# A change to a kernel

A Trainium2 kernel in raw Bass. Each change is traced through the code before it is run; then its result is given, and at the end why.

## The inputs

From the reference program:

~~~python
D_MODEL = 1024
BATCH = 1
SEQ = 512
DEPTH = 2
CHUNK = 64
D_FF = 2816
SSD_WIDTH = D_MODEL // 2
SSD_HEAD_DIM = 64
SSD_HEADS = SSD_WIDTH // SSD_HEAD_DIM
SSD_GROUPS = 2
SSD_STATE = 64
SSD_CONV = 4
SSD_CONV_DIM = SSD_WIDTH + 2 * SSD_GROUPS * SSD_STATE
HG_WIDTH = D_MODEL - SSD_WIDTH
HG_HEADS = 8
HG_VAL_HEAD = HG_WIDTH // HG_HEADS
HG_KEY_HEAD = 64
HG_KEY_DIM = HG_HEADS * HG_KEY_HEAD
HG_CHUNK = 16
D_MIX = SSD_WIDTH + HG_WIDTH
D_PROJ = SSD_WIDTH + SSD_CONV_DIM + SSD_HEADS + 2 * HG_KEY_DIM + 2 * HG_WIDTH
NORM_EPS = 1e-6
kernel_name = "hymba_ssd_hgrn2_macaron_trunk"
_drawn_inputs = setup_inputs
def setup_inputs(seed: int = 0) -> dict:
    key = jax.random.key(seed)
    ks = jax.random.split(key, 24)
    f32 = jnp.float32
    def nrm(k, shape, fan_in):
        return jax.random.normal(k, shape, f32) * (fan_in ** -0.5)
    def gain(k, shape):
        return 1.0 + 0.05 * jax.random.normal(k, shape, f32)
    u = jax.random.uniform(ks[11], (DEPTH, SSD_HEADS), f32)
    dt0 = jnp.exp(u * (jnp.log(0.1) - jnp.log(0.001)) + jnp.log(0.001))
    dt_bias = dt0 + jnp.log(-jnp.expm1(-dt0))
    return {
        "x": jax.random.normal(ks[0], (BATCH, SEQ, D_MODEL), f32),
        "ffn1_norm": gain(ks[1], (DEPTH, D_MODEL)),
        "ffn1_w_gate": nrm(ks[2], (DEPTH, D_MODEL, D_FF), D_MODEL),
        "ffn1_w_up": nrm(ks[3], (DEPTH, D_MODEL, D_FF), D_MODEL),
        "ffn1_w_down": nrm(ks[4], (DEPTH, D_FF, D_MODEL), D_FF),
        "mix_norm": gain(ks[5], (DEPTH, D_MODEL)),
        "w_in": nrm(ks[6], (DEPTH, D_MODEL, D_PROJ), D_MODEL),
        "ssd_conv_w": nrm(ks[7], (DEPTH, SSD_CONV, SSD_CONV_DIM), SSD_CONV),
        "ssd_conv_b": 0.02 * jax.random.normal(ks[8], (DEPTH, SSD_CONV_DIM), f32),
        "ssd_dt_bias": dt_bias,
        "ssd_a_log": jnp.log(jax.random.uniform(ks[9], (DEPTH, SSD_HEADS), f32, 1.0, 16.0)),
        "ssd_d": gain(ks[10], (DEPTH, SSD_HEADS)),
        "ssd_norm_w": gain(ks[12], (DEPTH, SSD_WIDTH)),
        "hg_lb_logits": 0.5 * jax.random.normal(ks[13], (DEPTH, HG_KEY_DIM), f32),
        "hg_norm_w": gain(ks[14], (DEPTH, HG_VAL_HEAD)),
        "w_out": nrm(ks[15], (DEPTH, D_MIX, D_MODEL), D_MIX),
        "ffn2_norm": gain(ks[16], (DEPTH, D_MODEL)),
        "ffn2_w_gate": nrm(ks[17], (DEPTH, D_MODEL, D_FF), D_MODEL),
        "ffn2_w_up": nrm(ks[18], (DEPTH, D_MODEL, D_FF), D_MODEL),
        "ffn2_w_down": nrm(ks[19], (DEPTH, D_FF, D_MODEL), D_FF),
        "final_norm": gain(ks[20], (D_MODEL,)),
    }
def setup_inputs(seed=0):
    import zlib
    import numpy as np
    out = dict(_drawn_inputs(seed))
    spreads = {}
    factors = {'ssd_conv_b': 2.851}
    for name, (base, spread) in spreads.items():
        noise = np.random.default_rng([zlib.crc32(name.encode()), seed]).standard_normal(out[name].shape)
        drawn = base * np.exp(spread * noise) if base else spread * noise
        out[name] = __import__('jax').numpy.asarray(drawn.astype(out[name].dtype))
    for name, factor in factors.items():
        out[name] = (out[name] * factor).astype(out[name].dtype)
    return out
~~~

## The kernel

This version passes the check below. Parts that the changes do not touch are left out, as marked.

~~~python
import numpy as np
import concourse.bass as bass
from concourse import mybir
from concourse.alu_op_type import AluOpType as ALU
from contextlib import ExitStack
F32 = mybir.dt.float32
F32R = mybir.dt.float32r
I32 = mybir.dt.int32
ACT = mybir.ActivationFunctionType
AX = mybir.AxisListType
P = 128
DEPTH = 2
T = 512
TC = T // P
D = 1024
KD = D // P
FF = 2816
NJ = FF // P
SSD_W = 512
GN = 128
NP = 4
# ... lines 22 to 28 left out
NS = 4
BW = KD * P
UP_BLOCKS = 2 * NJ
DN_PIECES = [(0, 8), (8, 15), (15, 22)]
DN_BLOCKS = KD * len(DN_PIECES)
PROJ = ([("f", 0), ("f", 1), ("f", 2), ("f", 3), ("q", 0)]
# ... lines 35 to 57 left out
W = FFN2 + UP_BLOCKS + DN_BLOCKS
assert W % NS == 0 and MIX0 % NS == 0 and FFN2 % NS == 0
LAST_BLOCK = {n: MIX0 + i for i, (n, _, _) in enumerate(PBLOCKS)}
VALUES0 = MIX0 + PBLOCKS.index((-1, 0, 2))
assert VALUES0 + VALUES - 1 == LAST_BLOCK[-1]
WN = 0
CW = WN + 3 * KD
CB = CW + 6 * 4
SN = CB + 6
DC = SN + NP
HN = DC + NP
DTB = HN + 1
ALOG = DTB + 1
NIN = ALOG + 1
LB = NIN
OLB = LB + NP
# ... lines 74 to 85 stand in the diff
        self.sem, self.per, self.first = sem, per, before + credit + 1
    def upto(self, l, k):
        return l * self.per + (k + self.first)
class Steps:
    def __init__(self, eng, sem):
        self.eng, self.sem, self.base, self.n = eng, sem, 0, 0
    def did(self, ins):
        ins.then_inc(self.sem, 1)
# ... lines 94 to 100 stand in the diff
            return at.enter_context(nc.sbuf_tensor(name, shape, dt))
        def ev(name, per=0, before=0, credit=0):
            return Event(ctx.enter_context(nc.semaphore(name)), per, before, credit)
        par = sb("par", [P, NCOL])
        par_all = sb("par_all", [P, DEPTH, NCOL])
# ... lines 106 to 111 stand in the diff
        rg = sb("rg", [P, TC])
        rt2 = sb("rt2", [P, 2, TC], F32R)
        rg2 = sb("rg2", [P, 2, TC], F32R)
        ntn = sb("ntn", [P, 2, TC * 8])
        headsum = sb("headsum", [P, NP * 8])
        ones = sb("ones", [P, 1])
        pick2 = sb("pick2", [40, 8], F32R)
        ROW = 4 * T
        pad = sb("pad", [P, -((nc.sbuf_base + 31) // 32 * 32) % ROW // 4])
        assert nc.sbuf_base % ROW == 0, nc.sbuf_base
        hhi = sb("hhi", [P, KD, T], F32R)
        hlo = sb("hlo", [P, KD, T], F32R)
# ... lines 124 to 126 left out
        arena = sb("arena", [P, REGION // 4])
        raw = sb("raw", [P, NS, BW])
        whi = sb("whi", [P, NS, BW], F32R)
        wlo = sb("wlo", [P, NS, BW], F32R)
        x = sb("x", [P, KD, T])
        r = sb("r", [P, T])
        acbs = sb("acbs", [40, T], F32R)
        acc = sb("acc", [P, T])
        sq = sb("sq", [P, T])
        g2 = sb("g2", [P, 2, T])
        u2 = sb("u2", [P, 2, T])
        ident = sb("ident", [P, P])
        identr = sb("identr", [P, P], F32R)
        causal = sb("causal", [P, P])
        keep16 = sb("keep16", [P, T])
        def place(name, shape, kib, dt=F32, start=0):
            assert start + kib * 1024 + 4 * int(np.prod(shape[1:])) <= REGION, name
            return nc.alloc_sbuf_tensor_at(name, shape, dt, offset=base + start + int(kib * 1024))
# ... lines 145 to 150 stand in the diff
        cbm = place("cbm", [P, 2, TC, P], 12)
        acb = place("acb", [8, T], 16)
        dts = place("dts", [P, 2, TC, 8], 18)
        wend = place("wend", [P, TC, 8], 18.5)
        xr = place("xr", [P, T + 3], 19)
        th = place("th", [P, 2, T], 23.25)
        def put(name, shape, kib, dt=F32):
            return place(name, shape, kib, dt, S0)
# ... lines 159 to 161 left out
        e1 = [put(f"e1_{i}", [P, T], kib) for i, kib in enumerate((12, 50))]
        e2 = [put(f"e2_{i}", [P, T], kib) for i, kib in enumerate((14, 52))]
        e4 = [put(f"e4_{i}", [P, T], kib) for i, kib in enumerate((16, 54))]
        kdt = put("kdt", [P, TC, P], 20)
        w1 = [put(f"w1_{i}", [P, T], kib) for i, kib in enumerate((18, 56))]
        w2 = [place("w2_0", [P, T], 21.25), put("w2_1", [P, T], 58)]
# ... lines 168 to 170 left out
        e3 = [put(f"e3_{i}", [P, T], kib) for i, kib in enumerate((42, 60))]
# ... lines 172 to 195 left out
        olo = [put(f"olo{p}", [P, T], kib, F32R) for p, kib in enumerate((40, 2, 60, 58))]
        eh = u2
        ps = ctx.enter_context(nc.psum_tensor("ps", [P, 8, T], F32))
        def bank(i):
            return ps[:, i, :]
# ... lines 201 to 221 stand in the diff
        x_sum = ev("x_sum", 3 * KD, KD)
        norm_sum = ev("norm_sum", 3)
        norm_rms = ev("norm_rms", 3)
        norm_spread = ev("norm_spread", 3)
        g_out = ev("g_out", 2 * NJ, credit=2)
        u_out = ev("u_out", 2 * NJ, credit=2)
        silu_g = ev("silu_g", 2 * NJ)
        hid = ev("hid", 2 * NJ)
        hid_high = ev("hid_high", 2 * NJ)
        hid_low = ev("hid_low", 2 * NJ)
        dve_step = ctx.enter_context(nc.semaphore("dve_step"))
        proj_out = ev("proj_out", NPROJ, credit=3)
        tanh = ev("tanh", len(TANHS))
        tanh_used = ev("tanh_used", len(TANHS), credit=2)
# ... lines 236 to 299 left out
        ssd_low = ev("ssd_low", NP)
        out_turned = ev("out_turned")
        out_act = ev("out_act")
        out_dve = ev("out_dve")
# ... lines 304 to 317 stand in the diff
                    sp.dma_start(dst, src).then_inc(full[q].sem, 16)
                def ffn(wb, up, dn, i0):
                    with sp.Fori(0, UP_BLOCKS // NS - i0) as i:
                        for q in range(NS):
                            load(wb + NS * i0 + NS * i + q, q, raw[:, q, :], up[l, NS * i + q])
                    for m in range(KD):
                        for s, (j0, j1) in enumerate(DN_PIECES):
                            w = wb + UP_BLOCKS + 3 * m + s
                            load(w, w % NS, raw[:, w % NS, 0:(j1 - j0) * P], dn[l, m, :, j0 * P:j1 * P])
                ffn(0, up1, dn1, 1)
                for i, (n, k0, k1) in enumerate(PBLOCKS):
                    w = MIX0 + i
                    if n == AT["dt", 0]:
                        load(w, w % NS, raw[:, w % NS, :].rearrange("p (k m) -> p k m", k=KD)[:, :, 0:8],
                             dtw[l])
                    elif n < 0:
                        load(w, w % NS, raw[:, w % NS, :], mix[l, mix_row(n, k0)])
                    else:
                        load(w, w % NS, raw[:, w % NS, 0:(k1 - k0) * P],
                             mix[l, mix_row(n), :, k0 * P:k1 * P])
                for m in range(KD):
                    w = OUT0 + m
                    load(w, w % NS, raw[:, w % NS, :], mix[l, MIX_ROWS + m])
# ... lines 341 to 353 stand in the diff
                ins.then_inc(consts.sem, 1)
                pool.wait_ge(consts.sem, n)
            made(pool.memset(ident[:], 0.0), 1)
            made(pool.affine_select(out=ident[:], in_=ident[:], compare_op=ALU.not_equal, fill=1.0, base=0,
# ... lines 358 to 360 left out
            made(pool.affine_select(out=causal[:], in_=causal[:], compare_op=ALU.is_ge, fill=0.0, base=0,
                                    pattern=[[1, P]], channel_multiplier=-1), 5)
            made(pool.memset(keep16[:], 1.0), 6)
            made(pool.memset(keep16[:, 0:T:CH], 0.0), 7)
# ... lines 365 to 394 stand in the diff
                    act.wait_ge(full[q].sem, 16 * ((w - q) // NS + l * (W // NS)) + 16)
                    act.wait_ge(blk.sem, blk.upto(l, w - NS))
                    act.activation(whi[:, q, :], raw[:, q, :], ACT.Copy).then_inc(high.sem, 1)
                def hi_i(wb, i, q):
                    act.wait_ge(full[q].sem, 16 * (wb // NS + 1) + 16 * i + l * (16 * W // NS))
                    act.wait_ge(blk.sem, blk.upto(l, wb + q - NS) + NS * i)
                    act.activation(whi[:, q, :], raw[:, q, :], ACT.Copy).then_inc(high.sem, 1)
                def ffn(c, wb, k0, gain0):
                    def hidden(i, first):
                        for jj in range(2):
                            k = NJ * c + jj
                            if first:
                                hi_i(wb + NS, i, 2 * jj)
                            act.wait_ge(g_out.sem, g_out.upto(l, k) + 2 * i)
                            act.activation(g2[:, jj, :], g2[:, jj, :], ACT.Silu).then_inc(silu_g.sem, 1)
                            if not first:
                                hi_i(wb + NS, i, 2 * jj)
                            act.wait_ge(hid.sem, hid.upto(l, k) + 2 * i)
                            act.activation(ahi[:, 2 * i + jj, :], u2[:, jj, :], ACT.Copy).then_inc(hid_high.sem, 1)
                            hi_i(wb + NS, i, 2 * jj + 1)
                    hidden(0, True)
                    with act.Fori(1, NJ // 2) as i:
# ... lines 417 to 423 left out
                act.wait_ge(par_set.sem, par_set.upto(l, 0))
                ffn(0, 0, 0, WN)
                def ready(e, k=0):
                    act.wait_ge(e.sem, e.upto(l, k))
# ... lines 428 to 435 left out
                def conv_start(t, n):
                    i = {"B": CONV_B, "C": CONV_C}.get(t, t)
                    ready(proj_out, n)
                    do(conv_first, conv_src(t), xr[:, 0:T], ACT.Identity,
                       scale=par[:, CW + 4 * i:CW + 4 * i + 1], bias=par[:, CB + i:CB + i + 1])
# ... lines 441 to 469 left out
                def ssd_exps(p):
# ... lines 471 to 478 left out
                    for h in range(2):
                        k = 2 * p + h
                        for c in range(TC):
                            do(seg, lm[:, h, c * P:(c + 1) * P], in_tiles(bank(4 + h))[:, c, :], ACT.Relu,
                               scale=-1.0, bias=dts[:, 1, c, k:k + 1])
# ... lines 484 to 516 left out
                for n, (kind, pr) in enumerate(PROJ):
# ... lines 518 to 567 left out
                    if n == AT["z", 0]:
                        ready(to_end)
                        do(to_end_exp, wend[:], wend[:], ACT.Exp)
                    if kind == "xs":
                        conv_start(pr, n)
                        conv_tanh(pr)
                    if kind == "z":
# ... lines 575 to 580 left out
                    if kind == "g" and pr:
# ... lines 582 to 587 left out
                ssd_hi(2)
                ssd_hi(3)
                for m in range(KD):
                    hi(OUT0 + m + NS)
# ... lines 592 to 602 stand in the diff
            did, settle = own.did, own.settle
            tt, ts, stt = dve.tensor_tensor, dve.tensor_scalar, dve.scalar_tensor_tensor
            def rsqrt(e, rms, parts, src, scale):
                n, dst = src.shape[1], rms[:]
                ms, tmp = ntn[:, 0, 0:n], ntn[:, 1, 0:n]
                did(ts(ms, src, scale, EPS, ALU.mult, ALU.add))
                settle()
                did(ts(dst.bitcast(I32), ms.bitcast(I32), -0.5, MAGIC, ALU.mult, ALU.add))
                for step in range(3):
                    settle()
                    did(stt(tmp, dst, -0.5, dst, ALU.mult, ALU.mult))
                    settle()
                    did(tt(tmp, tmp, ms, ALU.mult))
                    settle()
                    ins = stt(dst, tmp, 1.5, dst, ALU.add, ALU.mult)
# ... lines 618 to 623 left out
                settle()
                did(dve.tensor_copy(parts[:, 0, :], dst))
                settle()
                tt(parts[:, 1, :], dst, parts[:, 0, :].bitcast(F32), ALU.subtract).then_inc(e.sem, 1)
            def residual(l, k, gain, update):
# ... lines 629 to 638 stand in the diff
                else:
                    dve.wait_ge(x_sum.sem, x_sum.upto(l, k - 1))
                    tt(acc[:], acc[:], sq[:], ALU.add).then_inc(x_sum.sem, 1)
            def norm(l, ph):
                dve.wait_ge(norm_sum.sem, norm_sum.upto(l, ph))
                rsqrt(norm_rms, rt, rt2, bank(NORM)[:, 0:TC], 1.0 / D)
            def norm_copy(l, ph):
                dve.wait_ge(norm_spread.sem, norm_spread.upto(l, ph))
                did(dve.tensor_copy(r[:], bank(NORM)))
# ... lines 648 to 698 stand in the diff
                    dve.wait_ge(e.sem, e.upto(l, k))
                def made(e, ins):
                    ins.then_inc(e.sem, 1)
                def alone():
                    settle()
# ... lines 704 to 709 stand in the diff
                    alone()
                    with dve.Fori(0, NJ // 2) as i:
                        for jj in range(2):
                            k = NJ * c + jj
                            dve.wait_ge(blk.sem, blk.upto(l, wb + 2 * jj) + NS * i)
                            made(g_out, tt(g2[:, jj, :], bank(jj), r[:], ALU.mult))
                            dve.wait_ge(blk.sem, blk.upto(l, wb + 2 * jj + 1) + NS * i)
                            made(u_out, tt(u2[:, jj, :], bank(2 + jj), r[:], ALU.mult))
                            dve.wait_ge(u_out.sem, u_out.upto(l, k) + 2 * i)
                            dve.wait_ge(silu_g.sem, silu_g.upto(l, k) + 2 * i)
                            made(hid, tt(u2[:, jj, :], g2[:, jj, :], u2[:, jj, :], ALU.mult))
# ... lines 721 to 726 stand in the diff
                            return stt(x[:, m, :], bank(DOWN + m % 2), 0.5, x[:, m, :], ALU.mult, ALU.add)
                        residual(l, k0 + m, col(gain0 + m), down)
                ffn(0, 0, 0, WN)
                norm(l, 1)
                def evac(n):
                    kind, p = PROJ[n]
                    ready(blk, LAST_BLOCK[n])
                    src = bank(n % 3)
                    if kind == "f":
                        made(proj_out, tt(g2[:, p % 2, :], src, r[:], ALU.mult))
                    elif kind == "dt":
                        made(proj_out, tt(dtb[:], src[0:8, :], r[0:8, :], ALU.mult))
                    elif kind in ("B", "C", "xs"):
                        made(proj_out, tt(xr[:, 3:T + 3], src, r[:], ALU.mult))
                    else:
                        before = [t for t in TANHS[:TANHS.index((kind, p))] if t[0] != "cv"]
                        if before:
                            ready(tanh_used, TANHS.index(before[-1]))
                        made(proj_out, stt(g2[:, 0, :], src, 0.5, r[:], ALU.mult, ALU.mult))
                def silu(kind, half, dst, e=None):
                    i = TANHS.index(kind)
                    ready(tanh, i)
                    made(tanh_used, stt(dst, th[:, i % 2, :], 1.0, half, ALU.add, ALU.mult))
# ... lines 750 to 817 left out
                def hg_tables():
# ... lines 819 to 821 left out
                    def products(dst, decays, firsts):
                        did(dve.tensor_tensor_scan(dst, decays, firsts, 0.0, ALU.mult, ALU.add))
# ... lines 824 to 1067 left out
                ssd_norm(2)
                ssd_norm(3)
                ssd_lo(2)
                ssd_lo(3)
# ... lines 1072 to 1078 stand in the diff
            own.base, own.n = ahead + DEPTH * DVE_STEPS, 0
# ... lines 1080 to 1102 stand in the diff
                mm(dst, whi[:, q, s], mh, start=start, stop=False)
                mm(dst, whi[:, q, s], ml, start=False, stop=False)
                return mm(dst, wlo[:, q, s], mh, start=False, stop=stop)
            def norm_products(l, ph):
                pe.wait_ge(x_sum.sem, x_sum.upto(l, KD * ph - 1))
                for c in range(TC):
                    last = mm(bank(NORM)[:, c:c + 1], acc[:, c * P:(c + 1) * P], ones[:, 0:1],
                              start=True, stop=True)
                last.then_inc(norm_sum.sem, 1)
            def spread(e, dst, parts):
                for c in range(TC):
                    for part in range(2):
                        last = mm(dst[:, c * P:(c + 1) * P], parts[:, part, c:c + 1].to_broadcast([P, P]), identr[:],
                                  start=part == 0, stop=part == 1)
                last.then_inc(e.sem, 1)
            def norm_spreads(l, ph):
                pe.wait_ge(norm_rms.sem, norm_rms.upto(l, ph))
                spread(norm_spread, bank(NORM), rt2)
            def h_tile(k):
                return hhi[:, k, :], hlo[:, k, :]
            with pe.Fori(0, DEPTH) as l:
                def ready(e, k=0):
                    pe.wait_ge(e.sem, e.upto(l, k))
                def norm_steps(ph, n, k):
                    if n == 0 and k in (0, KD - 1):
                        ready(x_low, KD * ph - KD + (KD - 2 if k == 0 else KD - 1))
                    if (n, k) == (0, 5):
                        norm_products(l, ph)
                    if (n, k) == (1, 3):
                        norm_spreads(l, ph)
                def ffn(c, wb):
                    ph = 2 * c
                    def begin(i, q):
                        jj, kind = q // 2, q % 2
# ... lines 1137 to 1142 stand in the diff
                        for step in range(KD + NS - 1):
# ... lines 1144 to 1150 stand in the diff
                                    last = tile_products(q, k)
                                if k == KD - 1:
                                    last.then_inc(blk.sem, 1)
                            if step == KD - 2:
# ... lines 1155 to 1174 stand in the diff
                            for s, (j0, j1) in enumerate(DN_PIECES):
                                w = wb + UP_BLOCKS + 3 * mm4 + s
                                ready(hid_low, NJ * c + j1 - 1)
                                pe.wait_ge(split.sem, split.upto(l, w) + 12 * i)
                                for j in range(j0, j1):
                                    last = products(bank(DOWN + mm4 % 2), w % NS, j - j0,
                                                    (ahi[:, j, :], alo[:, j, :]), j == 0, j == NJ - 1)
                                last.then_inc(blk.sem, 1)
                ffn(0, 0)
                def cols_of(c):
                    return slice(c * P, (c + 1) * P)
                def values(i, w):
                    q = w % NS
                    for c in range(TC):
                        for kk in range(2):
                            k = 2 * i + kk
                            rows = slice(kk * T, kk * T + T)
                            mm(bank(4 + c), hhi[:, k, cols_of(c)], whi[:, q, rows], start=k == 0, stop=False)
                            mm(bank(4 + c), hlo[:, k, cols_of(c)], whi[:, q, rows], start=False, stop=False)
                            last = mm(bank(4 + c), hhi[:, k, cols_of(c)], wlo[:, q, rows],
                                      start=False, stop=k == KD - 1)
                    last.then_inc(blk.sem, 1)
                def dt_turn():
                    for a, src in enumerate((dtb, acb)):
# ... lines 1199 to 1427 left out
                SOON, LATE = (0, 1, 4, 5, 6), (7, 2, 3)
                def out_products(m, ks):
                    w = OUT0 + m
                    for k in ks:
                        if m == 0:
                            if k < NP:
                                ready(ssd_low, k)
                            else:
# ... lines 1436 to 1442 stand in the diff
                    ready(split, OUT0 + m)
                    if m >= 2:
                        ready(proj_out, NPROJ - 2)
                    out_products(m, SOON)
                    if m == 0:
                        group_sums(1)
                    if m == 2:
                        group_spreads(1)
                for m in range(4):
# ... lines 1452 to 1458 stand in the diff
            for i, (half, c) in enumerate(OUT_PIECES):
                if i in (0, TC):
                    pe.wait_ge(x_low.sem, x_low.upto(DEPTH, half * KD // 2 - KD // 2 - 1))
                if i == TC:
                    norm_products(DEPTH, 0)
                if OUT_BANKS[i] == NORM:
                    pe.wait_ge(norm_rms.sem, norm_rms.upto(DEPTH, 0))
                for j in range(KD // 2):
                    m = half * (KD // 2) + j
                    dst = bank(OUT_BANKS[i])[:, j * P:(j + 1) * P]
                    mm(dst, hhi[:, m, c * P:(c + 1) * P], identr[:], start=True, stop=False)
                    last = mm(dst, hlo[:, m, c * P:(c + 1) * P], identr[:], start=False, stop=True)
                last.then_inc(out_turned.sem, 1)
def kernel(**inputs):
    import concourse.bacc as bacc
    from concourse.bass_utils import run_bass_kernel_spmd
    a = {k: np.asarray(v) for k, v in inputs.items()}
    def tile_cols(v):
        return np.moveaxis(v.reshape(*v.shape[:-1], -1, P), -1, -2)
    def k_major(w, j0, n):
        w = w[:, :, j0:j0 + n]
        return w.reshape(w.shape[0], -1, P, n).transpose(0, 2, 1, 3)
# ... lines 1481 to 1483 left out
    def up(gate, up_):
        t = np.stack([col_tiles(gate), col_tiles(up_)], axis=2)
        return np.ascontiguousarray(t.reshape(DEPTH, UP_BLOCKS, P, BW))
    def rows8(v):
        out = np.zeros((DEPTH, P, 1), np.float32)
        out[:, :8, 0] = v
        return out
    following = np.concatenate([a["ffn1_norm"][1:], a["final_norm"][None]])
    cols = np.concatenate([
        tile_cols(a["mix_norm"]), tile_cols(a["ffn2_norm"]), tile_cols(following),
        a["ssd_conv_w"].reshape(DEPTH, 4, 6, P).transpose(0, 3, 2, 1).reshape(DEPTH, P, 24),
        tile_cols(a["ssd_conv_b"]), tile_cols(a["ssd_norm_w"]),
        tile_cols(np.repeat(a["ssd_d"], HALF, axis=1)),
        np.tile(a["hg_norm_w"], (1, 2))[:, :, None],
# ... lines 1498 to 1503 left out
        starts[name], at = at, at + width
    blocks = [k_major(w_in, starts[kind] + P * p, P).reshape(DEPTH, P, BW) for kind, p in PROJ if kind != "dt"]
    values = k_major(w_in, starts["i"], 4 * P)
    blocks[VALUES_AFTER + 1:VALUES_AFTER + 1] = [values[:, :, 2 * i:2 * i + 2].reshape(DEPTH, P, BW) for i in range(VALUES)]
# ... lines 1508 to 1514 stand in the diff
        "mix": np.ascontiguousarray(mix), "dtw": np.ascontiguousarray(k_major(w_in, starts["dt"], 8)),
        "up2": up(a["ffn2_w_gate"], a["ffn2_w_up"]), "dn2": np.ascontiguousarray(col_tiles(a["ffn2_w_down"])),
    }
    nc = bacc.Bacc("TRN2", target_bir_lowering=False, num_devices=1)
    aps = [nc.dram_tensor(f"in_{k}", v.shape, mybir.dt.from_np(v.dtype), kind="ExternalInput").ap()
           for k, v in arrays.items()]
    out = nc.dram_tensor("out_0", a["x"].shape, F32, kind="ExternalOutput").ap()
    trunk_kernel(nc, *aps, out)
    r = run_bass_kernel_spmd(nc, [{f"in_{k}": v for k, v in arrays.items()}], core_ids=[0])
    return r.results[0]["out_0"]
~~~

## The check

Each version is built for the chip and then run in the instruction-level simulator with its race detector on. The run must end, and the outputs must be finite and agree with the reference within bounds. A version can fail by a data race, a semaphore race, a deadlock, NaN or inf, wrong values, a read of memory that it has not written, or a refusal by the build. The simulator fills memory that was never written with NaN and refuses most reads of bytes that still belong to an earlier tile.

## Change 1, to the kernel above

~~~diff
--- before.py
+++ after.py
@@ -74,12 +74,12 @@
 NEGA = OLB + NP
 NCOL = NEGA + 1
 CONV_B, CONV_C = 4, 5
-LEADS = (0, 1, 3, 4)
+LW = BW // 2
 OUT_PIECES = [(half, c) for half in range(2) for c in range(TC)]
 OUT_BANKS = (0, 1, 2, 3, 4, 5, 7, 6)
 TANHS = ([("q", 0), ("q", 1), ("cv", "B"), ("q", 2), ("cv", "C"), ("q", 3), ("g", 0)]
          + [x for p in range(NP) for x in (("cv", p), ("z", p))] + [("g", 1), ("g", 2), ("g", 3)])
-DVE_STEPS = 152
+DVE_STEPS = 162
 CONVS = ["B", "C", 0, 1, 2, 3]
 class Event:
     def __init__(self, sem, per=0, before=0, credit=0):
@@ -94,7 +94,7 @@
         self.n += 1
     def settle(self):
         self.eng.wait_ge(self.sem, self.base + self.n)
-def trunk_kernel(nc, x_in, cols, first_norm, logits, lead, up1, dn1, mix, dtw, up2, dn2, out):
+def trunk_kernel(nc, x_cols, cols, first_norm, logits, lead, up1, dn1, mix, dtw, up2, dn2, out):
     ctx = ExitStack()
     with ctx:
         def sb(name, shape, dt=F32, at=ctx):
@@ -106,6 +106,7 @@
         first = sb("first", [P, KD])
         lg = sb("lg", [P, DEPTH, NP])
         lt = sb("lt", [P, 3, NP])
+        lp = sb("lp", [P, DEPTH, NP])
         spare = sb("spare", [1, 1])
         rt = sb("rt", [P, TC])
         rh = sb("rh", [P, TC * 8])
@@ -145,6 +146,7 @@
         ahi = place("ahi", [P, NJ, T], 0, F32R)
         alo = place("alo", [P, NJ, T], 44, F32R)
         stage = place("stage", [P, TC, D], 0)
+        sq8 = place("sq8", [P, KD, T], 72)
         b = place("b", [P, NP, T], 0)
         cf = place("cf", [P, T], 8)
         bt = place("bt", [P, TC, P], 10)
@@ -201,21 +203,24 @@
         def in_tiles(ap):
             return ap.rearrange("p (c t) -> p c t", c=TC)
         DOWN, NORM = 4, 6
-        MIXED = (4, 5, 0, 2)
+        MIXED = (4, 5, 0, 2, 4, 5, 7, 6)
         GROUP0 = (TC - 1) * P
         loaded = ev("loaded")
-        x_part = [ev(f"x_part{i}") for i in range(4)]
+        gain_in = ev("gain_in")
+        x_in = [ev(f"x_in{m}") for m in range(KD)]
+        lead_in = [ev(f"lead_in{q}") for q in range(NS)]
+        lead_high = ev("lead_high")
+        lead_split = ev("lead_split")
         stored = ev("stored")
         consts = ev("consts")
         full = [ev(f"raw_full{s}") for s in range(NS)]
         high = ev("high", W)
-        split = ev("split", W)
+        split = ev("split", W, credit=1)
         blk = ev("blk", W)
         par_set = ev("par_set", 1)
         lg_max = ev("lg_max")
         lg_exp = ev("lg_exp")
-        x_turned = ev("x_turned")
-        x_tile = ev("x_tile", 3 * KD, KD, 2)
+        x_tile = ev("x_tile", 3 * KD, credit=2)
         x_high = ev("x_high", 3 * KD, KD)
         x_low = ev("x_low", 3 * KD, KD)
         x_sq = ev("x_sq", 3 * KD, KD)
@@ -304,14 +309,11 @@
         block = ctx.enter_context(nc.Block())
         @block.sync
         def _(sp):
-            sp.dma_start(par_all[:, :, 0:NIN], cols).then_inc(loaded.sem, 16)
-            sp.dma_start(first[:], first_norm).then_inc(loaded.sem, 16)
-            sp.dma_start(lg[:], logits).then_inc(loaded.sem, 16)
-            for i in range(4):
-                part = slice(i * D // 4, (i + 1) * D // 4)
-                sp.dma_start(stage[:, :, part], x_in.rearrange("b (c p) d -> p (b c) d", p=P)[:, :, part])\
-                    .then_inc(x_part[i].sem, 16)
-                sp.dma_start(raw[:, i, :], lead[0, i]).then_inc(full[i].sem, 16)
+            for m in range(KD):
+                sp.dma_start(x[:, m, :], x_cols[m]).then_inc(x_in[m].sem, 16)
+                q, part = m % NS, slice(m // NS * LW, m // NS * LW + LW)
+                sp.dma_start(raw[:, q, part], lead[0, q, :, part])\
+                    .then_inc((full if m >= NS else lead_in)[q].sem, 16)
             with sp.Fori(0, DEPTH) as l:
                 def load(w, q, dst, src):
                     sp.wait_ge(split.sem, split.upto(l, w - NS))
@@ -341,13 +343,12 @@
                 ffn(FFN2, up2, dn2, 0)
                 for q in range(NS):
                     load(W + q, q, raw[:, q, :], lead[l + 1, q])
-            for i, (half, c) in enumerate(OUT_PIECES):
-                made = out_dve if i % 2 else out_act
-                sp.wait_ge(made.sem, i // 2 + 1)
-                piece = slice(half * T, half * T + T)
-                sp.dma_start(out.rearrange("b (c p) d -> p (b c) d", p=P)[:, c, piece], stage[:, c, piece])\
+            for c in range(TC):
+                sp.wait_ge(out_act.sem, c + 1)
+                sp.wait_ge(out_dve.sem, c + 1)
+                sp.dma_start(out.rearrange("b (c p) d -> p (b c) d", p=P)[:, c, :], stage[:, c, :])\
                     .then_inc(stored.sem, 16)
-            sp.wait_ge(stored.sem, 16 * len(OUT_PIECES))
+            sp.wait_ge(stored.sem, 16 * TC)
         @block.gpsimd
         def _(pool):
             def made(ins, n):
@@ -365,30 +366,46 @@
             made(pool.memset(headsum[:], 0.0), 8)
             made(pool.memset(headsum[0:HALF, 0:31:10], 1.0), 9)
             made(pool.memset(headsum[HALF:P, 1:32:10], 1.0), 10)
-            with pool.Fori(0, DEPTH * W // NS + 1) as i:
+            pool.sem_inc(split.sem, 1)
+            for q in range(NS):
+                pool.wait_ge(lead_split.sem, NS + q + 1)
+                pool.sem_inc(split.sem, 1)
+            with pool.Fori(1, DEPTH * W // NS + 1) as i:
                 for q in range(NS):
                     pool.wait_ge(high.sem, NS * i + (q + 1))
                     pool.tensor_tensor(wlo[:, q, :], raw[:, q, :], whi[:, q, :].bitcast(F32),
                                        ALU.subtract).then_inc(split.sem, 1)
         @block.scalar
         def _(act):
-            act.wait_ge(lg_max.sem, 1)
-            act.activation(lg[:], lg[:], ACT.Exp).then_inc(lg_exp.sem, 1)
-            act.activation(par_all[:, :, NEGA:NEGA + 1], par_all[:, :, ALOG:ALOG + 1], ACT.Exp)\
-               .then_inc(lg_exp.sem, 1)
+            act.dma_start(first[:], first_norm).then_inc(gain_in.sem, 16)
+            act.dma_start(par_all[:, :, 0:NIN], cols).then_inc(loaded.sem, 16)
+            act.dma_start(lg[:], logits).then_inc(loaded.sem, 16)
+            def squares(l, k):
+                act.wait_ge(x_sum.sem, x_sum.upto(l, k - 1))
+                act.activation(sq[:], x[:, k % KD, :], ACT.Square).then_inc(x_sq.sem, 1)
             def residual(l, k, gain):
                 m = k % KD
                 act.wait_ge(x_tile.sem, x_tile.upto(l, k))
                 act.activation(hhi[:, m, :], x[:, m, :], ACT.Copy, scale=gain).then_inc(x_high.sem, 1)
-                if not (isinstance(l, int) and l == 0 and k == -KD):
-                    act.wait_ge(x_sum.sem, x_sum.upto(l, k - 1))
-                act.activation(sq[:], x[:, m, :], ACT.Square).then_inc(x_sq.sem, 1)
+                squares(l, k)
+            act.preload_act_table_set("exp_and_others")
+            act.wait_ge(gain_in.sem, 16)
             for m in range(KD):
-                residual(0, m - KD, first[:, m:m + 1])
-                if m in LEADS:
-                    q = LEADS.index(m)
+                q = m % NS
+                act.wait_ge(x_in[m].sem, 16)
+                act.activation(hhi[:, m, :], x[:, m, :], ACT.Copy, scale=first[:, m:m + 1]).then_inc(x_high.sem, 1)
+                if m < NS:
+                    act.wait_ge(lead_in[q].sem, 16)
+                    act.activation(whi[:, q, 0:LW], raw[:, q, 0:LW], ACT.Copy).then_inc(lead_high.sem, 1)
+                else:
                     act.wait_ge(full[q].sem, 16)
-                    act.activation(whi[:, q, :], raw[:, q, :], ACT.Copy).then_inc(high.sem, 1)
+                    act.activation(whi[:, q, LW:BW], raw[:, q, LW:BW], ACT.Copy).then_inc(high.sem, 1)
+                act.activation(sq8[:, m, :], x[:, m, :], ACT.Square).then_inc(x_sq.sem, 1)
+                if m == NS - 1:
+                    act.wait_ge(lg_max.sem, 1)
+                    act.activation(lg[:], lg[:], ACT.Exp).then_inc(lg_exp.sem, 1)
+                    act.activation(par_all[:, :, NEGA:NEGA + 1], par_all[:, :, ALOG:ALOG + 1], ACT.Exp)\
+                       .then_inc(lg_exp.sem, 1)
             with act.Fori(0, DEPTH) as l:
                 def hi(w, q=None):
                     q = w % NS if q is None else q
@@ -592,11 +609,10 @@
                     residual(l, KD + m, par[:, WN + KD + m:WN + KD + m + 1])
                 ffn(1, FFN2, 2 * KD, WN + 2 * KD)
             act.wait_ge(norm_rms.sem, norm_rms.upto(DEPTH, 0))
-            for i, (half, c) in enumerate(OUT_PIECES):
-                if i % 2 == 0:
-                    act.wait_ge(out_turned.sem, i + 1)
-                    act.activation(stage[:, c, half * T:half * T + T], bank(OUT_BANKS[i]), ACT.Copy,
-                                   scale=rt[:, c:c + 1]).then_inc(out_act.sem, 1)
+            for c in range(TC):
+                act.wait_ge(out_turned.sem, c + 1)
+                act.activation(stage[:, c, 0:T], bank(OUT_BANKS[c]), ACT.Copy,
+                               scale=rt[:, c:c + 1]).then_inc(out_act.sem, 1)
         @block.vector
         def _(dve):
             own = Steps(dve, dve_step)
@@ -629,10 +645,15 @@
                 update(k % KD).then_inc(x_tile.sem, 1)
                 low_and_sum(l, k, gain)
             def low_and_sum(l, k, gain):
+                low_part(l, k, gain)
+                sum_of_squares(l, k)
+            def low_part(l, k, gain):
                 m = k % KD
                 dve.wait_ge(x_high.sem, x_high.upto(l, k))
                 stt(hlo[:, m, :], x[:, m, :], gain, hhi[:, m, :].bitcast(F32), ALU.mult, ALU.subtract)\
                     .then_inc(x_low.sem, 1)
+            def sum_of_squares(l, k):
+                m = k % KD
                 dve.wait_ge(x_sq.sem, x_sq.upto(l, k))
                 if m == 0:
                     dve.tensor_copy(acc[:], sq[:]).then_inc(x_sum.sem, 1)
@@ -648,51 +669,41 @@
             for e, n in ((g_out, 2), (u_out, 2), (proj_out, 3), (x_tile, 2), (tanh_used, 2)):
                 for _ in range(n):
                     dve.sem_inc(e.sem, 1)
-            dve.wait_ge(loaded.sem, 48)
-            did(dve.tensor_copy(lt[:, 0, :], lg[:, 0, :]))
-            for d in range(1, DEPTH):
-                settle()
-                did(tt(lt[:, 0, :], lt[:, 0, :], lg[:, d, :], ALU.max))
-            settle()
-            tt(lg[:], lg[:], lt[:, 0:1, :].to_broadcast([P, DEPTH, NP]), ALU.subtract).then_inc(lg_max.sem, 1)
-            did(ts(par_all[:, :, CW:SN], par_all[:, :, CW:SN], 0.5, None, ALU.mult))
-            dve.wait_ge(lg_exp.sem, 2)
-            did(ts(par_all[:, :, NEGA:NEGA + 1], par_all[:, :, NEGA:NEGA + 1], -1.0, None, ALU.mult))
-            did(dve.tensor_copy(lt[:, 0, :], lg[:, 0, :]))
-            for d in range(1, DEPTH):
-                settle()
-                did(tt(lt[:, 0, :], lt[:, 0, :], lg[:, d, :], ALU.add))
-            settle()
-            did(dve.reciprocal(lt[:, 1, :], lt[:, 0, :]))
-            settle()
-            did(tt(lg[:], lg[:], lt[:, 1:2, :].to_broadcast([P, DEPTH, NP]), ALU.mult))
-            settle()
-            did(dve.tensor_copy(lt[:, 2, :], lg[:, 0, :]))
-            for d in range(DEPTH):
-                settle()
-                if d:
-                    did(tt(lt[:, 2, :], lt[:, 2, :], lg[:, d, :], ALU.add))
-                    settle()
-                did(tt(par_all[:, d, LB:LB + NP], lt[:, 2, :], lg[:, 0, :], ALU.subtract))
-            settle()
-            did(ts(par_all[:, :, OLB:OLB + NP], par_all[:, :, LB:LB + NP], -1.0, 1.0, ALU.mult, ALU.add))
             dve.wait_ge(consts.sem, 10)
-            def turned_in(m):
-                dve.wait_ge(x_turned.sem, m + 1)
-                dve.tensor_copy(x[:, m, :], bank(DOWN + m % 4)).then_inc(x_tile.sem, 1)
-            turned_in(0)
-            for m in range(KD):
-                if m + 1 < KD:
-                    turned_in(m + 1)
-                low_and_sum(0, m - KD, first[:, m:m + 1])
             did(dve.tensor_copy(identr[:], ident[:]))
             did(tt(pick2[:], ident[0:40, 0:8], ident[0:40, 32:40], ALU.add))
             did(ts(acbs[:], keep16[0:40, :], 0.0, None, ALU.mult))
+            def lead_low(m):
+                q, part = m % NS, slice(m // NS * LW, m // NS * LW + LW)
+                dve.wait_ge(high.sem if m >= NS else lead_high.sem, q + 1)
+                tt(wlo[:, q, part], raw[:, q, part], whi[:, q, part].bitcast(F32), ALU.subtract)\
+                    .then_inc(lead_split.sem, 1)
+            def first_sum(m):
+                dve.wait_ge(x_sq.sem, m + 1)
+                if m == 1:
+                    tt(acc[:], sq8[:, 0, :], sq8[:, 1, :], ALU.add).then_inc(x_sum.sem, 1)
+                elif m:
+                    dve.wait_ge(x_sum.sem, m)
+                    tt(acc[:], acc[:], sq8[:, m, :], ALU.add).then_inc(x_sum.sem, 1)
+            dve.sem_inc(x_sum.sem, 1)
+            for m in range(KD):
+                low_part(0, m - KD, first[:, m:m + 1])
+                lead_low(m)
+                if m == 1:
+                    dve.wait_ge(loaded.sem, 32)
+                    did(tt(lt[:, 0, :], lg[:, 0, :], lg[:, 1, :], ALU.max))
+                    settle()
+                    tt(lg[:], lg[:], lt[:, 0:1, :].to_broadcast([P, DEPTH, NP]), ALU.subtract)\
+                        .then_inc(lg_max.sem, 1)
+                if m >= NS:
+                    first_sum(2 * (m - NS))
+                    first_sum(2 * (m - NS) + 1)
             ahead = own.n
             with dve.Fori(0, DEPTH) as l:
                 own.base, own.n = l * DVE_STEPS + ahead, 0
                 dve.wait_ge(dve_step, own.base)
                 dve.wait_ge(x_low.sem, x_low.upto(l, -1))
+                dve.wait_ge(lg_exp.sem, 2)
                 dve.tensor_copy(par[:], par_all[:, l, :]).then_inc(par_set.sem, 1)
                 dve.wait_ge(par_set.sem, par_set.upto(l, 0))
                 def ready(e, k=0):
@@ -704,6 +715,22 @@
                     did(dve.memset(spare[:], 0.0))
                 def col(c):
                     return par[:, c:c + 1]
+                def gate_bounds():
+                    did(ts(par[:, CW:SN], par[:, CW:SN], 0.5, None, ALU.mult))
+                    did(ts(par[:, NEGA:NEGA + 1], par[:, NEGA:NEGA + 1], -1.0, None, ALU.mult))
+                    did(tt(lt[:, 0, :], lg[:, 0, :], lg[:, 1, :], ALU.add))
+                    settle()
+                    did(dve.reciprocal(lt[:, 1, :], lt[:, 0, :]))
+                    settle()
+                    did(tt(lp[:], lg[:], lt[:, 1:2, :].to_broadcast([P, DEPTH, NP]), ALU.mult))
+                    settle()
+                    did(tt(lt[:, 2, :], lp[:, 0, :], lp[:, 1, :], ALU.add))
+                    did(tt(par_all[:, 0, LB:LB + NP], lp[:, 0, :], lp[:, 0, :], ALU.subtract))
+                    settle()
+                    did(tt(par_all[:, 1, LB:LB + NP], lt[:, 2, :], lp[:, 0, :], ALU.subtract))
+                    settle()
+                    did(dve.tensor_copy(par[:, LB:LB + NP], par_all[:, l, LB:LB + NP]))
+                    did(ts(par[:, OLB:OLB + NP], par_all[:, l, LB:LB + NP], -1.0, 1.0, ALU.mult, ALU.add))
                 def ffn(c, wb, k0, gain0):
                     norm(l, 2 * c)
                     norm_copy(l, 2 * c)
@@ -721,6 +748,8 @@
                             dve.wait_ge(hid_high.sem, hid_high.upto(l, k) + 2 * i)
                             made(hid_low, tt(alo[:, 2 * i + jj, :], u2[:, jj, :],
                                              ahi[:, 2 * i + jj, :].bitcast(F32), ALU.subtract))
+                    if c == 0:
+                        gate_bounds()
                     for m in range(KD):
                         def down(m):
                             ready(blk, wb + UP_BLOCKS + 3 * m + 2)
@@ -1072,7 +1101,7 @@
                 for m in range(KD):
                     def mixed(m):
                         ready(blk, OUT0 + m)
-                        return stt(x[:, m, :], bank(MIXED[m % 4]), 1.0, x[:, m, :], ALU.mult, ALU.add)
+                        return stt(x[:, m, :], bank(MIXED[m]), 1.0, x[:, m, :], ALU.mult, ALU.add)
                     residual(l, KD + m, col(WN + KD + m), mixed)
                 ffn(1, FFN2, 2 * KD, WN + 2 * KD)
                 assert own.n == DVE_STEPS, own.n
@@ -1080,23 +1109,14 @@
             dve.wait_ge(norm_sum.sem, norm_sum.upto(DEPTH, 0))
             rsqrt(norm_rms, rt, None, bank(NORM)[:, 0:TC], 1.0 / D)
             dve.wait_ge(norm_rms.sem, norm_rms.upto(DEPTH, 0))
-            for i, (half, c) in enumerate(OUT_PIECES):
-                if i % 2:
-                    dve.wait_ge(out_turned.sem, i + 1)
-                    dve.tensor_scalar(stage[:, c, half * T:half * T + T], bank(OUT_BANKS[i]), rt[:, c:c + 1], None,
-                                      ALU.mult).then_inc(out_dve.sem, 1)
+            for c in range(TC):
+                dve.wait_ge(out_turned.sem, TC + c + 1)
+                dve.tensor_scalar(stage[:, c, T:2 * T], bank(OUT_BANKS[TC + c]), rt[:, c:c + 1], None,
+                                  ALU.mult).then_inc(out_dve.sem, 1)
         @block.tensor
         def _(pe):
             mm = pe.matmul
             pe.wait_ge(consts.sem, 10)
-            for m in range(KD):
-                pe.wait_ge(x_part[m // 2].sem, 16)
-                if m >= 4:
-                    pe.wait_ge(x_tile.sem, x_tile.upto(0, m - KD - 4))
-                for c in range(TC):
-                    last = pe.transpose(bank(DOWN + m % 4)[:, c * P:(c + 1) * P], stage[:, c, m * P:(m + 1) * P],
-                                        ident[:])
-                last.then_inc(x_turned.sem, 1)
             def products(dst, q, piece, moving, start, stop):
                 s = slice(piece * P, piece * P + P)
                 mh, ml = moving
@@ -1137,6 +1157,12 @@
                         free = (g_out, u_out)[kind]
                         pe.wait_ge(free.sem, free.upto(l, NJ * c + jj - 2) + 2 * i)
                         pe.wait_ge(split.sem, split.upto(l, wb + q) + NS * i)
+                    def begin_lead(q):
+                        jj, kind = q // 2, q % 2
+                        free = (g_out, u_out)[kind]
+                        pe.wait_ge(free.sem, free.upto(l, NJ * c + jj - 2))
+                        pe.wait_ge(lead_split.sem, q + 1)
+                        pe.wait_ge(split.sem, l * (W + q + 1) + 1)
                     def tile_products(q, k):
                         return products(bank(2 * (q % 2) + q // 2), q, k, h_tile(k), k == 0, k == KD - 1)
                     def up_staggered():
@@ -1144,7 +1170,14 @@
                             for q in range(NS):
                                 k = step - q
                                 if k == 0:
-                                    begin(0, q)
+                                    if c == 0:
+                                        begin_lead(q)
+                                    else:
+                                        begin(0, q)
+                                        if q < 2:
+                                            ready(x_tile, KD + MIXED.index(2 * q))
+                                if c == 0 and k == KD // 2:
+                                    ready(split, wb + q)
                                 if q == 0 and k < KD:
                                     ready(x_low, KD * ph - KD + k)
                                 if 0 <= k < KD:
@@ -1155,20 +1188,15 @@
                                 norm_products(l, ph)
                             if step == KD:
                                 norm_spreads(l, ph)
-                    def up(i, peeled):
+                    def up(i):
                         for q in range(NS):
                             begin(i, q)
                             for k in range(KD):
-                                if peeled:
-                                    norm_steps(ph, q, k)
                                 last = tile_products(q, k)
                             last.then_inc(blk.sem, 1)
-                    if c == 0:
-                        up_staggered()
-                    else:
-                        up(0, True)
+                    up_staggered()
                     with pe.Fori(1, NJ // 2) as i:
-                        up(i, False)
+                        up(i)
                     with pe.Fori(0, 2) as i:
                         for mm4 in range(4):
                             pe.wait_ge(x_tile.sem, x_tile.upto(l, KD * ph + mm4 - 2) + 4 * i)
@@ -1436,7 +1464,7 @@
                                 ready(hg_low, k - NP)
                         moving = ((shi[:, k, :], slo[:, k, :]) if k < NP
                                   else (ohi[:, k - NP, :], olo[k - NP][:]))
-                        last = products(bank(MIXED[m % 4]), w % NS, k, moving, k == SOON[0], k == LATE[-1])
+                        last = products(bank(MIXED[m]), w % NS, k, moving, k == SOON[0], k == LATE[-1])
                     return last
                 ready(head_used, 3)
                 for m in range(4):
@@ -1452,7 +1480,8 @@
                     out_products(m, LATE).then_inc(blk.sem, 1)
                 for m in range(4, KD):
                     ready(split, OUT0 + m)
-                    ready(x_tile, KD + m - 4)
+                    if m < 6:
+                        ready(x_tile, KD + m - 4)
                     out_products(m, SOON)
                     out_products(m, LATE).then_inc(blk.sem, 1)
                 ffn(1, FFN2)
@@ -1508,7 +1537,7 @@
     up1 = up(a["ffn1_w_gate"], a["ffn1_w_up"])
     mix = np.concatenate([np.stack(blocks, axis=1), col_tiles(a["w_out"])], axis=1)
     arrays = {
-        "x": a["x"], "cols": np.ascontiguousarray(cols.transpose(1, 0, 2)),
+        "x": np.ascontiguousarray(a["x"][0].T.reshape(KD, P, T)), "cols": np.ascontiguousarray(cols.transpose(1, 0, 2)),
         "first_norm": np.ascontiguousarray(tile_cols(a["ffn1_norm"][0])),
         "logits": np.ascontiguousarray(tile_cols(a["hg_lb_logits"]).transpose(1, 0, 2)),
         "lead": np.concatenate([up1[:, :NS], up1[-1:, :NS]]), "up1": np.ascontiguousarray(up1[:, NS:]), "dn1": np.ascontiguousarray(col_tiles(a["ffn1_w_down"])),
~~~

### Trace

1. Hunks, in order.
   - Constants: `LEADS` goes, `LW = BW // 2` comes, `DVE_STEPS` 152→162.
   - Buffers: `lp` (32 B) and `sq8` (arena 72 to 88 KiB).
   - Events: `MIXED` gets eight entries. `x_in`, `lead_in`, `lead_high`, `lead_split` and `gain_in` are new. `split` gains credit 1, and `x_tile` drops its 8 before-counts.
   - SP: eight x loads and eight half lead blocks; four output stores.
   - Pool: `split` credits tied to `lead_split`; its loop starts at 1.
   - ACT: small DMAs, table preload, split lead conversion, squares into `sq8`, exponentials at m = 3.
   - DVE: halved prologue, and `gate_bounds()` inside the layer loop.
   - DVE and PE: `MIXED[m]`, staggered up phase for both FFNs, output split by half.
   - Host: x is passed transposed.

2. Space. The small buffers from `par` to `pick2`, padded to 32 B, total 1824 B with `lp`. If the allocator starts at a multiple of 2048, the pad shrinks from 256 to 224 B and later addresses stay put. `sq8` ends at 72+16 = 88 KiB, exactly where `alo` ends (44+44). Later `alo` writes are by DVE, after its own `sq8` reads and the intervening waits. This closes.

3. Input x. `a["x"][0].T.reshape(KD, P, T)` gives `x[p, m, t]`, as the PE transpose did. ACT waits `x_in[m]` at 16 and increments `x_high`. DVE's `low_part` waits `x_high.upto(0, m-8)` = m+1, so DVE inherits both the x and `first` loads. `first` itself is covered by `gain_in` at 16.

4. Lead blocks, q = 0. SP loads columns 0:512 into `lead_in[0]` and 512:1024 into `full[0]`. ACT converts each half and raises `lead_high` to 1, later `high` to 1. DVE subtracts at m = 0 and m = 4, so `lead_split` reads 1 and 5. Pool sets `split` to 1, waits for 5, then sets it to 2 = `split.upto(0, 0)`. For q = 3: `lead_split` 8, `split` 5. Pool's i = 1, q = 0 waits `high` 5 and makes `split` 6 = `upto(0, 4)`. Counts agree.

5. Does PE read a half too early? `begin_lead(q)` waits `lead_split >= q + 1`, enough for pieces 0 to 3. At k = 4, `ready(split, wb + q)` waits q+2, which follows the second half. For l = 1, `l * (W + q + 1) + 1` = W+q+2 = `split.upto(1, q)`. SP reloads slot 0 only at `split` 2, after both halves were read. Closed.

6. Sums. `dve.sem_inc(x_sum.sem, 1)` plus seven adds (m = 1 to 7) makes 8. Trip m = 2 waits `x_sum` 2, so the m = 1 write of `acc` has landed; m = 7 waits 7. ACT's k = 0 residual and PE's norm wait for 8. `x_tile` now has first = 3: two credits plus the k = 0 update gives 3. PE's down phase at l = 0 waits 1 and 2, met by the credits.

7. Deadlock in the prologue? ACT at m = 3 waits `lg_max`. DVE issues it at m = 1, needing only `x_high` 2, `lead_high` 2 and `loaded` 32. The two `loaded` DMAs share a semaphore, but the wait takes their full sum. No cycle.

8. `gate_bounds()` has ten `did` calls: two scalings, the sum, reciprocal, product, second sum, two bounds, copy and the last `ts`. 152+10 = 162. Dependent pairs have a `settle()` between them. Layer 0 gives p0-p0 = 0, layer 1 gives (p0+p1)-p0, as before. Halving `CW:SN` and negating `NEGA` act on the fresh `par` copy, so they are not applied twice.

9. What does that fresh copy read? The layer loop starts with `dve.wait_ge(lg_exp.sem, 2)` and then `dve.tensor_copy(par[:], par_all[:, l, :])`, all NCOL = 74 columns. The DMA writes `par_all[:, :, 0:NIN]`, columns 0 to 64. ACT writes `NEGA`, column 73. Columns 65 to 68 (`LB`) and 69 to 72 (`OLB`) were written before the loop by the removed block:
   `did(tt(par_all[:, d, LB:LB + NP], ...))` and `did(ts(par_all[:, :, OLB:OLB + NP], ...))`.

10. Who writes them now, before the first trip? `gate_bounds()` writes `par_all[:, 0, LB:LB + NP]` and `par_all[:, 1, LB:LB + NP]`, but is called after the up loop of `ffn(0, ...)`, well after the copy. It writes `OLB` only into `par`. The Pool lines left out lie between the ident and causal constants, with step 5 next, and the printed prologues of the other engines touch nothing there. At l = 0 eight columns of never-written bytes are read. At l = 1 `LB` holds layer 0's values, but the four `OLB` columns of `par_all` are still unwritten.

11. Does the junk reach a result? `did(dve.tensor_copy(par[:, LB:LB + NP], ...))` and the `OLB` line overwrite those columns of `par` before the mixer needs them. The final numbers would be right. The fault is the read itself.

12. Output projection banks. `MIXED` puts m = 4, 5 in banks 4, 5, guarded by `ready(x_tile, KD + m - 4)`. Banks 7 and 6 serve m = 6, 7 with no wait. Their previous readers are in left-out lines; m = 0's late pieces wait `ssd_low`, which points to the norm bank having been read, but bank 7 cannot be settled. In `up_staggered` for c = 1, q = 0 (bank 0) waits x_tile 8+2 and q = 1 (bank 2) waits 8+3, the matching consumers. Norm products for ph = 2 wait `x_sum` for k = 15, after DVE read bank 6 for m = 7. Closed except for bank 7.

13. Output. PE raises `out_turned` in order 1 to 8. ACT takes 1 to 4 from banks 0 to 3, DVE takes 5 to 8 from banks 4, 5, 7, 6. SP waits both at c+1 and finally 4×16 on `stored`. Closed. Whether the builder offers `preload_act_table_set("exp_and_others")` is not settled by the printed lines.

14. Weighing. The semaphore counts, steps and banks that can be checked hold. The one certain departure, on every schedule, is the layer-0 copy of `par_all` over columns 65 to 72, before anything wrote them. It is met early, and the check names such a read as a failure. It could also be reported as NaN on the way, or be harmless if only consumed values are examined. The forecast is a failure by a read of unwritten memory.

Verdict before the run: it reads memory that it has not written, or goes out of bounds (chance of passing: 42 in 100).

### Result

The version read memory that it had not written, or went out of bounds.

~~~text
RuntimeError: Attempt to read data for sbuf tensor par_all (id: 7) accessed memory that's partially uninitialized
~~~

## Trying a fix

Steps 9 and 10 found this fault. The message's `par_all` is the source of `dve.tensor_copy(par[:], par_all[:, l, :])`, and "partially uninitialized" fits columns 65 to 72, `LB` and `OLB`. The repair must keep the copy to loaded columns and bring `NEGA` over separately.

~~~diff
--- before.py
+++ after.py
@@ -705,5 +705,5 @@
                 dve.wait_ge(x_low.sem, x_low.upto(l, -1))
                 dve.wait_ge(lg_exp.sem, 2)
-                dve.tensor_copy(par[:], par_all[:, l, :]).then_inc(par_set.sem, 1)
+                dve.tensor_copy(par[:, 0:NIN], par_all[:, l, 0:NIN]).then_inc(par_set.sem, 1)
                 dve.wait_ge(par_set.sem, par_set.upto(l, 0))
                 def ready(e, k=0):
@@ -718,5 +718,5 @@
                 def gate_bounds():
                     did(ts(par[:, CW:SN], par[:, CW:SN], 0.5, None, ALU.mult))
-                    did(ts(par[:, NEGA:NEGA + 1], par[:, NEGA:NEGA + 1], -1.0, None, ALU.mult))
+                    did(ts(par[:, NEGA:NEGA + 1], par_all[:, l, NEGA:NEGA + 1], -1.0, None, ALU.mult))
                     did(tt(lt[:, 0, :], lg[:, 0, :], lg[:, 1, :], ALU.add))
                     settle()
~~~

The copy reads only columns 0 to 64, all loaded, and `gate_bounds` fills `LB`, `OLB` and `NEGA` of `par` from written columns. The `lg_exp` wait still precedes the `NEGA` read, and the step count stays 162. The risks are a left-out reader of those columns before `gate_bounds`, which is unlikely as the mixer comes later, and a second fault the first one hid, such as the unsettled bank 7. Passing is more likely than not. Chance of passing: 77 in 100.

The patched version passed the check.

The run confirms that the two-line patch passes; the patched version was not run on a chip. It cures the fault, since nothing now copies the unwritten columns, and gives up no overlap and no part of the change. The sentence "The repair must keep the copy to loaded columns and bring `NEGA` over separately" is too strong: writing `LB` and `OLB` of `par_all` before the layer loop would also do. With the narrower copy the second line is needed, because column 73 of `par` would otherwise be read for the negation before anything had written it; neither line was run alone.

## Why change 1 failed

The deciding rule, that the simulator refuses most reads of unwritten bytes, here even though the values are never used, comes from the message and the stated check. Before the change, the DVE prologue wrote every computed column ahead of the layer loop, and that protected the whole-row copy.

On a chip the junk would land in `par` columns that `gate_bounds()` overwrites before the mixer, and the printed FFN uses only gain columns, so only the checker objects (not run).

The trace in hindsight. The forecast was right, and by the real cause. Step 9 and the missing first writer in step 10 decided it. Step 11 rightly separated the read from the values.

In step 10, "At l = 1 `LB` holds layer 0's values" holds only if it means the values that layer 0's trip wrote. The copy at l = 1 reads `par_all[:, 1, LB:LB + NP]`, which that trip filled with layer 1's bound, (p0+p1)-p0.

Step 7's "needing only" is false as written: DVE also passes `dve.wait_ge(consts.sem, 10)` before it issues `lg_max`. Pool raises `consts` without waiting for another engine, so there is still no cycle.

Step 12 left bank 7 open and step 13 left `preload_act_table_set` open, both for want of printed lines. The patched version keeps both, so the build accepts the call and the simulator finds no conflict there; that settles nothing about bank 7 on a chip.

To carry over. When writes move to a later place, such as from before a loop into its body, check every read that now comes before them, such as a whole-row copy at the loop's head, for bytes whose first writer now comes later, even if the values read are overwritten before use.
